# A change to a kernel

A Trainium2 kernel in raw Bass. Each change is traced through the code before it is run; then its result is given, and at the end why.

## The inputs

From the reference program:

~~~python
D_MODEL = 2048
BATCH = 1
SEQ = 256
DEPTH = 1
MEM_LEN = 256
MEM_HEADS = 4
MEM_HEAD_DIM = D_MODEL // MEM_HEADS
BLOCK_Q = 128
SB_HEADS = 8
SB_HEAD_DIM = D_MODEL // 16
SB_WIDTH = SB_HEADS * SB_HEAD_DIM
DIFF_HEADS = 8
DIFF_V_DIM = D_MODEL // 16
DIFF_QK_DIM = DIFF_V_DIM // 2
DIFF_Q_WIDTH = DIFF_HEADS * 2 * DIFF_QK_DIM
DIFF_WIDTH = DIFF_HEADS * DIFF_V_DIM
MIX_WIDTH = SB_WIDTH + DIFF_WIDTH
IN_SPLITS = (SB_WIDTH, SB_WIDTH, SB_WIDTH, DIFF_Q_WIDTH, DIFF_Q_WIDTH, DIFF_WIDTH)
IN_WIDTH = sum(IN_SPLITS)
ROPE_DIM = DIFF_QK_DIM // 4
ROPE_THETA = 500000.0
PEER_HEADS = 8
N_KEYS = 128
N_EXPERTS = N_KEYS * N_KEYS
PEER_TOPK = 16
PEER_QUERY_DIM = 256
PEER_HALF = PEER_QUERY_DIM // 2
PEER_TOKEN_BLOCK = 128
LN_EPS = 1e-5
RMS_EPS = 1e-6
DEEPNORM_ALPHA = (2 * DEPTH) ** 0.25
DEEPNORM_BETA = (8 * DEPTH) ** -0.25
kernel_name = "hybrid_stickbreak_diffattn_peer_deepnorm"
_drawn_inputs = setup_inputs
def setup_inputs(seed: int = 0) -> dict:
    key = jax.random.key(seed)
    ks = jax.random.split(key, 24)
    f32 = jnp.float32
    beta = DEEPNORM_BETA
    nrm = lambda k, shape: jax.random.normal(k, shape, dtype=f32)
    col_scale = jnp.concatenate([jnp.ones((2 * SB_WIDTH,), f32), beta * jnp.ones((SB_WIDTH,), f32),
                                 jnp.ones((2 * DIFF_Q_WIDTH,), f32), beta * jnp.ones((DIFF_WIDTH,), f32)])
    mkv_scale = jnp.concatenate([jnp.ones((D_MODEL,), f32), beta * jnp.ones((D_MODEL,), f32)])
    return {
        "x": nrm(ks[0], (BATCH, SEQ, D_MODEL)),
        "mem": nrm(ks[1], (BATCH, MEM_LEN, D_MODEL)),
        "w_in": nrm(ks[2], (DEPTH, D_MODEL, IN_WIDTH)) * (D_MODEL ** -0.5) * col_scale,
        "sb_norm_gain": 1.0 + 0.02 * nrm(ks[3], (DEPTH, SB_HEADS, SB_HEAD_DIM)),
        "df_lambda": 0.1 * nrm(ks[4], (DEPTH, 4, DIFF_QK_DIM)),
        "df_subln_gain": 1.0 + 0.02 * nrm(ks[5], (DEPTH, DIFF_V_DIM)),
        "w_o": nrm(ks[6], (DEPTH, MIX_WIDTH, D_MODEL)) * (MIX_WIDTH ** -0.5) * beta,
        "ln1_gain": 1.0 + 0.02 * nrm(ks[7], (DEPTH, D_MODEL)),
        "ln1_bias": 0.02 * nrm(ks[8], (DEPTH, D_MODEL)),
        "w_mq": nrm(ks[9], (DEPTH, D_MODEL, D_MODEL)) * (D_MODEL ** -0.5),
        "w_mkv": nrm(ks[10], (DEPTH, D_MODEL, 2 * D_MODEL)) * (D_MODEL ** -0.5) * mkv_scale,
        "w_mo": nrm(ks[11], (DEPTH, D_MODEL, D_MODEL)) * (D_MODEL ** -0.5) * beta,
        "ln2_gain": 1.0 + 0.02 * nrm(ks[12], (DEPTH, D_MODEL)),
        "ln2_bias": 0.02 * nrm(ks[13], (DEPTH, D_MODEL)),
        "w_pq": nrm(ks[14], (DEPTH, D_MODEL, PEER_HEADS * PEER_QUERY_DIM)) * (D_MODEL ** -0.5),
        "peer_sub_keys": nrm(ks[15], (DEPTH, 2, N_KEYS, PEER_HALF)) * (PEER_HALF ** -0.5),
        "peer_u": nrm(ks[16], (DEPTH, N_EXPERTS, D_MODEL)) * (D_MODEL ** -0.5),
        "peer_v": nrm(ks[17], (DEPTH, N_EXPERTS, D_MODEL)) * beta,
        "ln3_gain": 1.0 + 0.02 * nrm(ks[18], (DEPTH, D_MODEL)),
        "ln3_bias": 0.02 * nrm(ks[19], (DEPTH, D_MODEL)),
    }
def setup_inputs(seed=0):
    import zlib
    import numpy as np
    out = dict(_drawn_inputs(seed))
    spreads = {}
    factors = {'df_lambda': 3.234,
     'ln3_gain': 23.036,
     'ln3_bias': 23.541,
     'df_subln_gain': 2.676,
     'sb_norm_gain': 2.927}
    for name, (base, spread) in spreads.items():
        noise = np.random.default_rng([zlib.crc32(name.encode()), seed]).standard_normal(out[name].shape)
        drawn = base * np.exp(spread * noise) if base else spread * noise
        out[name] = __import__('jax').numpy.asarray(drawn.astype(out[name].dtype))
    for name, factor in factors.items():
        out[name] = (out[name] * factor).astype(out[name].dtype)
    return out
~~~

## The kernel

This version passes the check below. Parts that the changes do not touch are left out, as marked.

~~~python
import math
from collections import namedtuple
from contextlib import ExitStack
import concourse.bass as bass
from concourse import mybir
F32 = mybir.dt.float32
F32R = mybir.dt.float32r
U32 = mybir.dt.uint32
ALU = mybir.AluOpType
ACT = mybir.ActivationFunctionType
AX_X = mybir.AxisListType.X
P = 128
BANK = 512
# ... lines 14 to 33 left out
def layer_program(nc, x, mem, w_in, sb_gain, df_lambda, df_gain, w_o, ln1_g, ln1_b, w_mq, w_mkv,
                  w_mo, ln2_g, ln2_b, w_pq, sub_keys, peer_u, peer_v, ln3_g, ln3_b, rope, out):
    D = x.shape[2]
    NT = x.shape[1] // P
    T = NT * P
    KB = D // P
    SK = 2
    NS = KB // SK
    NP = D // BANK
    SBH, DH = sb_gain.shape[1], sb_gain.shape[2]
# ... lines 44 to 49 left out
    MH = 4
    MB = KB // MH
# ... lines 52 to 58 left out
    picked_dram = nc.dram_tensor("x2_picked_scratch", (16, D), F32, kind="Internal").ap()
    gates_by_one = gates_dram.rearrange("(e one) -> e one", one=1)
    gates_by_expert = gates_dram.rearrange("(e t) -> e t", t=T)
    with ExitStack() as ctx:
        def sb(name, cols, dt=F32):
            return ctx.enter_context(nc.sbuf_tensor(name, [P, cols], dt))
# ... lines 65 to 67 left out
        RAW, SPLIT = 8, 4
# ... lines 69 to 73 left out
        def at(name, col, cols, dt=F32):
            return nc.alloc_sbuf_tensor_at(name, [P, cols], dt, offset=base + 4 * col)
# ... lines 76 to 87 left out
        before, neg_after, neg_ones = [masks[:, n * P:(n + 1) * P] for n in range(3)]
        causal = masks[:, 3 * P:3 * P + T]
        split_ring = at("split_ring", RAW * SC, 2 * SPLIT * SC, F32R)
        def blocks(r):
            return r[:, :].rearrange("p (k t) -> p k t", k=KB)
        def rows(r):
            return r[:, :].rearrange("p (t n) -> p t n", t=NT)
        def parts(hi, lo):
            return [[r[:, k * T:(k + 1) * T] for k in range(KB)] for r in (hi, lo)]
        def mixed_rest(k):
            kind, b, hh = k // SBH, k % SBH // 2, k % 2
            c = kind * D + hh * SBW + b * T
            return p3[:, c:c + T]
        xT = memT = parts(p0, p4)
        mixedT = [parts(p1, p3)[0], [mixed_rest(k) for k in range(KB)]]
        x1T = coT = x2T = parts(p1, p3)
        mixed_lo = p3[:, :].rearrange("p (m h n) -> p m h n", m=2, h=2)
        cqT = blocks(r0)
        sb_v, df_v = rows(r2)[:, :, 0:SBW], rows(r2)[:, :, SBW:D]
        z1 = rows(r0)
        x1 = rows(r2)
        df_qk = rows(r3)
        gain_b, bias_b = r4[:, 0:D], r4[:, D:2 * D]
        x_in, mkT, x2 = rows(r5), blocks(r5), rows(r5)
        mem_in, mv, key_scores = rows(r6), rows(r6), rows(r6)
# ... lines 113 to 115 left out
        UW = KB // 2 * P
# ... lines 117 to 119 left out
        EARLY, DENSE = 2, 2
        SPREAD = SEARCHES - EARLY - DENSE
        NATIVE = 6 * DENSE
# ... lines 123 to 147 left out
        x2_back, y_out = rows(at("x2_back", 0, RC)), rows(at("y_out", RC, RC))
# ... lines 149 to 184 left out
        c_p = ta[:, 0:MH * NT * T].rearrange("p (h t m) -> p h t m", h=MH, t=NT)
        c_pT = ta[:, 2048:4096].rearrange("p (h m q) -> p h m q", h=MH, m=NT)
# ... lines 187 to 189 left out
        def search_temps(r, c):
            def f(first, cols):
                return r[:, c + first:c + first + cols]
# ... lines 193 to 210 left out
        ps = ctx.enter_context(nc.psum_tensor("ps", [P, 8, BANK], F32))
        def bank(b, n=1):
            return ps[:, b:b + n, :].rearrange("p b c -> p (b c)")
        x_landed = [sem(f"x_landed{q}") for q in range(NP)]
# ... lines 215 to 221 left out
        proj_taken = sem("proj_taken")
# ... lines 223 to 234 left out
        cs_ready, cmax_ready, cp_ready, cn_ready = sem("cs_ready"), sem("cmax_ready"), sem("cp_ready"), sem("cn_ready")
        cT_ready, cT_copied = sem("cT_ready"), sem("cT_copied")
        co_ready, co_hi, co_copied = sem("co_ready"), sem("co_hi"), sem("co_copied")
# ... lines 238 to 256 left out
        PS = 2 * NS
        IN_PAIRS = w_in.shape[2] // (2 * BANK)
        MKV0 = IN_PAIRS
        WO0 = MKV0 + w_mkv.shape[2] // (2 * BANK)
        MQ0 = WO0 + NP // 2
        MO0 = MQ0 + NP // 2
        PQ0 = MO0 + NP // 2
        BODIES = SBH // 2
        CREDIT = 2
        HELD = 3
        QUERY_LOADS = PQ0 * (PS // RAW)
        block = ctx.enter_context(nc.Block())
        @block.sync
        def _(sp):
            def load_x(qs):
                for q in qs:
                    cols = slice(q * BANK, (q + 1) * BANK)
                    sp.dma_start(x_in[:, :, cols], x_rows[:, :, cols]).then_inc(x_landed[q], 16)
            def load_pair(w, i, pair, first=False):
                for j in range(PS):
                    if not (first and j < RAW):
                        sp.wait_ge(lo_ready, pair * PS + (j + 1 - RAW))
                    cols = w[0][:, bass.ds(i * 2 * BANK + (j // NS) * BANK, BANK)]
                    src = cols.rearrange("(s k p) n -> s p k n", s=NS, p=P)[j % NS]
                    dst = raw[j % RAW].rearrange("p (k n) -> p k n", k=SK)
                    sp.dma_start(dst, src).then_inc(w_landed[j % RAW], 16)
                    if first and j == 1:
                        load_x(range(2, NP))
# ... lines 285 to 287 left out
            with sp.Fori(1, IN_PAIRS) as i:
                load_pair(w_in, i, i)
            for w, first_pair in ((w_mkv, MKV0), (w_o, WO0), (w_mq, MQ0), (w_mo, MO0)):
                with sp.Fori(0, w.shape[2] // (2 * BANK)) as i:
                    load_pair(w, i, i + first_pair)
            def load_query_weights(pair, js):
                rows_of = w_pq[0].rearrange("(m q k s) n -> m q s k n", m=2, q=4, k=KB // 2)
                for j in js:
                    sp.wait_ge(lo_ready, (PQ0 + pair) * PS + (j + 1 - RAW))
                    m, k = j % NS // 4, SK * (j % 4)
                    cols = slice((2 * pair + j // NS) * BANK, (2 * pair + j // NS + 1) * BANK)
                    for q in range(4):
                        dst = raw[j % RAW][32 * q:32 * q + 32, :].rearrange("p (k n) -> p k n", k=SK)
                        sp.dma_start(dst, rows_of[m][q][:, k:k + SK, cols]).then_inc(w_landed[j % RAW], 16)
            load_query_weights(0, range(12))
            sp.wait_ge(x_ready, 2 * NP)
            sp.dma_start(x2_dram, r5[:, :]).then_inc(spilled, 16)
            for c in range(8):
                dst = picked_dram.rearrange("t (c k s) -> t c k s", c=8, s=32)[:, c]
                sp.dma_start(dst, by_mixed(x2[P - PICKED:P, 1, :])[:, c // 4, :, c % 4]).then_inc(spilled, 16)
            load_query_weights(0, range(12, PS))
            load_query_weights(1, range(PS))
            def load_u(i, h, slot):
                src = peer_u[0][bass.ds(i * P, P), h * (D // 2):(h + 1) * (D // 2)]
                src = src.rearrange("(c r) (q x) -> q r c x", c=4, q=4)
                for q in range(4):
                    dst = u_raw[slot][32 * q:32 * q + 32, :].rearrange("p (c x) -> p c x", c=4)
                    sp.dma_start(dst, src[q]).then_inc(u_landed[slot], 16)
# ... lines 316 to 322 left out
            with sp.Fori(0, (UNITS - 8) // 6 - 0) as n:
# ... lines 324 to 345 left out
            with sp.Fori(1, NKEY // 2) as i:
# ... lines 347 to 350 left out
            for n in range(2 * NT):
                t, cols = n // 2, slice(n % 2 * D // 2, (n % 2 + 1) * D // 2)
                sp.wait_ge(y_ready, n + 1)
                sp.dma_start(out_rows[:, t, cols], y_out[:, t, cols]).then_inc(y_stored, 16)
            sp.wait_ge(y_stored, 16 * 2 * NT)
        @block.tensor
        def _(pe):
# ... lines 358 to 365 left out
            def slices(kind, js, pair, acts, par, spare):
                b0 = 2 * par
                for j in js:
                    if j % NS == 0:
                        pe.wait_ge(proj_taken, pair * 2 + j // NS + CREDIT - spare)
                    pe.wait_ge(lo_ready, pair * PS + j + 1)
                    hi, lo = w_hi[j % SPLIT], w_lo[j % SPLIT]
                    for k in range(SK):
                        kk = j % NS * SK + k
                        a_hi, a_lo = acts[0][kk], acts[1][kk]
                        first, last = kk == 0, kk == KB - 1
                        if kind == "rows":
                            for t in range(NT):
                                for n, (a, w) in enumerate(((a_hi, hi), (a_hi, lo), (a_lo, hi))):
                                    m = nc.tensor.matmul(ps[:, b0 + t, :], a[:, t * P:(t + 1) * P],
                                                         w[:, k * BANK:(k + 1) * BANK],
                                                         start=first and n == 0, stop=last and n == 2)
                        else:
                            for nb in range(4):
                                for n, (a, w) in enumerate(((a_hi, hi), (a_lo, hi), (a_hi, lo))):
                                    m = nc.tensor.matmul(ps[:, b0 + nb // 2, (nb % 2) * T:(nb % 2 + 1) * T],
                                                         w[:, k * BANK + nb * P:k * BANK + (nb + 1) * P], a,
                                                         start=first and nb % 2 == 0 and n == 0,
# ... lines 389 to 400 stand in the diff
            pe.wait_ge(consts_ready, 1)
            for g in range(8):
                if g % 2 == 0:
                    pe.wait_ge(x_landed[g // 2], 16)
                turn(x_in, g, g)
                if g == 3:
                    pe.wait_ge(turned_taken, 4)
                    slices("cols", range(2), 0, xT, 0, 1)
            slices("cols", range(2, 4), 0, xT, 0, 1)
            pe.wait_ge(turned_taken, 8)
            rest_of_pair(0, xT)
            section("cols", 1, 1, xT)
            section("rows", 2, 4, xT)
# ... lines 414 to 417 left out
            def attention_body(b, kind):
                pair = b + MKV0
                pe.wait_ge(k_staged, b + 1)
                pe.wait_ge(oT_copied, b * 2 - 1 + CREDIT)
# ... lines 422 to 428 left out
                pe.wait_ge(pT_copied, b * 2 + CREDIT)
# ... lines 430 to 435 left out
                slices(kind, range(0, 4), pair, memT, 0, 0)
                pe.wait_ge(dfT_copied, b * 2 + 2)
                pe.wait_ge(o_normed, b * 2 + CREDIT)
                pe.wait_ge(oT_copied, b * 2 + CREDIT)
# ... lines 440 to 453 left out
                slices(kind, range(4, 8), pair, memT, 0, 0)
# ... lines 455 to 469 left out
                slices(kind, range(8, 12), pair, memT, 0, 0)
                for hh in range(2):
                    pe.wait_ge(pT_copied, b * 2 + hh + 1 + CREDIT)
# ... lines 473 to 476 left out
                                     start=True, stop=False)
                    m = nc.tensor.matmul(ps[:, 6, hh * T + P:(hh + 1) * T], pT[hh][:, T:ZC],
                                         r2[:, bass.ds(v0 + D, DH)], start=False, stop=True)
                m.then_inc(do_ready, 1)
                pe.wait_ge(o_normed, b * 2 + 1 + CREDIT)
# ... lines 482 to 499 stand in the diff
                        pe.wait_ge(x_ready, first_chunk + g // 2 + chunks // 2)
                    turn(src, g, nth + g)
                    if g in (3, 7):
                        pe.wait_ge(turned_lo_ready, nth - 16 + g // 2 + 1)
                        slices("cols", range(g // 2 - 1, g // 2 + 1), pair, acts, 0, 1)
                pe.wait_ge(turned_taken, nth + 8)
                pe.wait_ge(turned_lo_ready, nth - 8)
# ... lines 507 to 530 stand in the diff
                    for m_t in range(NT):
# ... lines 532 to 539 stand in the diff
            m.then_inc(keysT_ready, 1)
            pe.wait_ge(keysT_copied, 1)
            turn_norm(x2, 24, 4, PQ0, x2T, 4)
            def key_products(pair, s):
                pe.wait_ge(proj_taken, pair * 2 + s + 1 + CREDIT)
                pe.wait_ge(ks_copied, pair * 2 + s - 2 * PQ0 + CREDIT - 1)
                for t in range(NT):
                    for n in range(4):
                        m = nc.tensor.matmul(ps[:, 4 + 2 * s + t, n * P:(n + 1) * P], pq_st[s][:, n, t * P:(t + 1) * P],
# ... lines 549 to 559 stand in the diff
                    kk = h * (KB // 2) + k
                    m = nc.tensor.matmul(ps[:, b, 0:ET], u_t[slot][:, k * P:(k + 1) * P], xw[:, kk * T:kk * T + ET],
                                         start=kk == 0, stop=kk == KB - 1)
                m.then_inc(u_used, 1)
            def split_unit(i, h, slot, b):
                def half_sums(u, halves, done):
                    for k in range(KB // 2):
                        kk = h * (KB // 2) + k
                        for n in halves:
                            m = nc.tensor.matmul(ps[:, b, 0:ET], u[:, k * P:(k + 1) * P], x2T[n][kk][:, 0:ET],
                                                 start=not done and kk == 0 and n == 0, stop=done and kk == KB - 1)
                    return m
                pe.wait_ge(u_hi_ready, i * 2 + (h + 1 - NATIVE))
                half_sums(u_hi[slot], (0, 1), False)
                pe.wait_ge(u_lo_ready, i * 2 + (h + 1 - NATIVE))
                half_sums(u_lo[slot], (0,), True).then_inc(u_used, 1)
            def plain_block(i, b):
# ... lines 577 to 589 stand in the diff
            done = NATIVE // 2 + SPREAD * PER // 2
            with pe.Fori(0, (NKEY - done) // 3) as m:
                for b in range(3):
                    split_block(m * 3 + (done + b), b)
            for i in range(NKEY - (NKEY - done) % 3, NKEY):
# ... lines 595 to 624 left out
            with pe.Fori(1, NKEY // 2 - 1) as i:
# ... lines 626 to 635 left out
        def _(act):
# ... lines 637 to 642 left out
            act.sem_inc(proj_taken, CREDIT)
            act.sem_inc(ks_copied, CREDIT)
            act.sem_inc(oT_copied, CREDIT)
            act.sem_inc(gelu_ready, HELD)
            act.sem_inc(pT_copied, CREDIT)
            def copy_turned(dst, nth, groups):
                for g in groups:
                    act.wait_ge(turned, nth + g + 1)
                    nc.scalar.activation(dst[:, g * 2 * T:(g + 1) * 2 * T], ps[:, 4 + (nth + g) % 4, :],
                                         ACT.Copy).then_inc(turned_hi, 1)
            def copy_turned_whole(dst, nth, whole_of):
                for g in range(8):
                    act.wait_ge(turned, nth + g + 1)
                    nc.scalar.activation(dst[:, g * 2 * T:(g + 1) * 2 * T], ps[:, 4 + g % 4, :], ACT.Copy)\
# ... lines 657 to 661 left out
            def split_hi(pair, js, start=False):
                for j in js:
                    nth = pair * (PS // RAW) + j // RAW + 1
                    if isinstance(pair, int) and nth > QUERY_LOADS:
                        act.wait_ge(w_landed[j % RAW], QUERY_LOADS * 16 + (nth - QUERY_LOADS) * 64)
                    else:
                        act.wait_ge(w_landed[j % RAW], nth * 16)
                    if not start:
                        act.wait_ge(w_used, pair * PS + (j + 1 - SPLIT))
                    nc.scalar.activation(w_hi[j % SPLIT], raw[j % RAW], ACT.Copy).then_inc(hi_ready, 1)
            def take(kind, dst, col, pair, s, b0):
                act.wait_ge(w_used, pair * PS + (s + 1) * NS)
                if kind == "rows":
                    nc.scalar.activation(dst[:, :, bass.ds(col, BANK)], ps[:, b0:b0 + 2, :],
                                         ACT.Copy).then_inc(proj_taken, 1)
                else:
                    nc.scalar.activation(dst[:, bass.ds(col, 2 * BANK)], bank(b0, 2), ACT.Copy).then_inc(proj_taken, 1)
            def split_pair(pair, take_panel=lambda s: None):
                for s in range(2):
                    split_hi(pair, range(4 + 8 * s, 11 + 8 * s))
                    take_panel(s)
                    split_hi(pair, [11 + 8 * s])
            def section(kind, dst, first_pair, pairs, width=BANK):
                with act.Fori(0, pairs) as i:
                    split_pair(i + first_pair,
                               lambda s: take(kind, dst, (i * 2 + s) * width, i + first_pair, s, 2 * s))
            for n in range(2):
                copy_turned(p0, 0, range(4 * n, 4 * n + 4))
                split_hi(0, range(2 * n, 2 * n + 2), start=True)
            act.wait_ge(roped, 1)
            nc.scalar.activation(lam_e, lam_s, ACT.Exp).then_inc(roped, 1)
            section("cols", r1, 0, 2, 2 * BANK)
            section("rows", sb_v, 2, 1)
            section("rows", df_qk, 3, 2)
            section("rows", df_v, 5, 1)
            copy_turned(p0, 8, range(8))
            def attention_body(b, kind):
# ... lines 699 to 702 left out
                for hh in range(2):
                    act.wait_ge(z_ready, b * 2 + hh + 1)
                    for dst, src, func, scale in ((e_z[hh], ps[:, 2 + hh, 0:ZC], ACT.Copy, SB_SCALE),
                                                  (sp_z[hh], e_z[hh], ACT.Abs, 1.0), (sp_z[hh], sp_z[hh], ACT.Exp, -1.0)):
                        steps.did(nc.scalar.activation(dst, src, func, scale=scale))
                        steps.wait()
                    nc.scalar.activation(sp_z[hh], sp_z[hh], ACT.Ln, bias=1.0).then_inc(e_ready, 1)
                    split_hi(pair, (4 + 2 * hh, 5 + 2 * hh))
# ... lines 711 to 723 left out
                dst, width = (r5, 2 * BANK) if kind == "cols" else (mv, BANK)
                i = b if kind == "cols" else b - BODIES // 2
                split_hi(pair, range(8, 11))
                take(kind, dst, i * 2 * width, pair, 0, 0)
                split_hi(pair, [11])
# ... lines 729 to 736 left out
                split_hi(pair, range(12, 16))
                act.wait_ge(do_ready, b + 1)
                for c in range(4):
                    m = nc.scalar.activation(s_t1[c // 2][:, 1, (c % 2) * P:(c % 2 + 1) * P], ps[:, 6, c * P:(c + 1) * P], ACT.Square,
                                             accum_out=dss[:, c:c + 1])
                m.then_inc(ss_ready, 1)
# ... lines 743 to 753 stand in the diff
                    steps.enter(b - first if first else b, 6)
                    attention_body(b, kind)
                steps.leave(BODIES // 2)
            with act.Fori(WO0, WO0 + NP // 2) as pair:
# ... lines 758 to 774 stand in the diff
                    .then_inc(co_hi, 1)
            for pair in range(MO0, MO0 + NP // 2):
                split_pair(pair)
            act.wait_ge(keysT_ready, 1)
            nc.scalar.activation(keysT[:, :], ps[:, 7, 0:2 * NKEY], ACT.Copy).then_inc(keysT_copied, 1)
            copy_turned_whole(p1, 24, [xw[:, g * 2 * T:(g + 1) * 2 * T] for g in range(8)])
            def copy_scores(n, tk, panels=NP):
                act.wait_ge(ks_copied, panels + CREDIT)
# ... lines 783 to 792 left out
            for i in range(NP // 2):
# ... lines 794 to 797 left out
                def take_queries(s):
                    act.wait_ge(w_used, (PQ0 + i) * PS + (s + 1) * NS)
                    if s == 0:
                        act.wait_ge(ks_copied, i * 2 + CREDIT)
                    nc.scalar.activation(pq_st[s].rearrange("p b t -> p (b t)"), bank(2 * s, 2),
                                         ACT.Copy).then_inc(proj_taken, 1)
                if i == 0:
                    split_hi(PQ0, range(4, 11))
                    take_queries(0)
                    split_hi(PQ0, [11])
                    take_scores(0)
                    copy_scores(0, tk_first, 1)
                    split_hi(PQ0, range(12, 19))
                    take_queries(1)
                    split_hi(PQ0, [19])
# ... lines 813 to 815 left out
                    split_hi(PQ0, range(20, 23))
                    gate_shares(0, tk_first)
                    split_hi(PQ0, [23])
                else:
                    split_hi(PQ0 + i, range(8, 11))
                    take_queries(0)
                    split_hi(PQ0 + i, [11])
                    take_scores(0)
                    gate_exps(1, tk_first)
                    split_hi(PQ0 + i, range(12, 16))
# ... lines 826 to 835 left out
            for m in range(DENSE):
                n = m + EARLY
                last = m == DENSE - 1
# ... lines 839 to 850 left out
            with act.Fori(0, SPREAD) as m:
                copy_scores(m + (EARLY + DENSE), tk_last)
                for b in range(PER // 2):
# ... lines 854 to 856 left out
                    if b == 5:
                        gate_exps(m + (EARLY + DENSE), tk_last)
                gate_shares(m + (EARLY + DENSE), tk_last)
            act.preload_act_table_set("gelu_and_others")
            done = NATIVE + SPREAD * PER
            with act.Fori(0, (UNITS - 4 - done) // 6) as n:
# ... lines 863 to 896 left out
            with act.Fori(1, ACTED // 2) as pair:
# ... lines 898 to 901 left out
            with act.Fori(ACTED // 2, NKEY // 2 - 1) as pair:
# ... lines 903 to 907 left out
        def _(pool):
            steps = Steps(pool, pool_step)
            pool.sem_inc(o_normed, CREDIT)
            for dst, v in ((ident, 0.0), (before, 1.0), (neg_after, -1.0), (neg_ones, -1.0), (causal, 0.0)):
                steps.did(pool.memset(dst[:, :], v))
# ... lines 913 to 936 left out
            def power(src, dst, nth):
                pool.wait_ge(ms_ready, nth)
                nc.gpsimd.tensor_tensor(dst, src, nhalf, ALU.pow).then_inc(rms_ready, 1)
# ... lines 940 to 954 left out
            pool.wait_ge(proj_taken, 2 * MKV0 + CREDIT)
            pool.wait_ge(roped, 3)
            stage(0)
            with pool.Fori(0, BODIES - 1) as b:
                attention_body(b)
            powers(BODIES - 1)
            pool.wait_ge(w_used, WO0 * PS)
            pool.dma_start(z1, x_rows).then_inc(z_landed, 16)
            for n, (g, b) in enumerate(((ln1_g, ln1_b), (ln2_g, ln2_b))):
# ... lines 964 to 980 left out
                if n == 0:
                    pool.wait_ge(cT_ready, MH)
# ... lines 983 to 986 left out
            pool.wait_ge(ks_ready, NP)
# ... lines 988 to 1026 left out
            for n in range(16):
# ... lines 1028 to 1030 left out
                dst = x2_back[:, t, q * T:(q + 1) * T].rearrange("p (k s) -> p k s", s=32)
                pool.dma_start(dst, src).then_inc(x2_landed, 16)
# ... lines 1033 to 1036 left out
        def _(dve):
# ... lines 1038 to 1041 left out
            def turned_lo(dst, nth, groups):
                for g in groups:
                    hi, lo = [r[:, g * 2 * T:(g + 1) * 2 * T] for r in dst]
# ... lines 1045 to 1047 left out
            def split_lo(pair, js):
                for j in js:
                    dve.wait_ge(hi_ready, pair * PS + j + 1)
                    nc.vector.tensor_tensor(w_lo[j % SPLIT], raw[j % RAW], w_hi[j % SPLIT].bitcast(F32),
                                            ALU.subtract).then_inc(lo_ready, 1)
            for n in range(2):
                turned_lo((p0, p4), 0, range(4 * n, 4 * n + 4))
                split_lo(0, range(2 * n, 2 * n + 2))
            dve.wait_ge(small_landed, 64)
            for n in range(2):
                steps.did(nc.vector.tensor_tensor(lam_pr, lam_in[:, 2 * n * QD:(2 * n + 1) * QD],
                                                  lam_in[:, (2 * n + 1) * QD:(2 * n + 2) * QD], ALU.mult))
# ... lines 1060 to 1063 left out
            steps.did(nc.vector.tensor_scalar(dfg[:, :], dfg[:, :], 1.0 - LAMBDA_INIT, None, ALU.mult))
# ... lines 1065 to 1067 left out
            with dve.Fori(0, IN_PAIRS - 1) as pair:
                split_lo(pair, range(4, 20))
            split_lo(IN_PAIRS - 1, range(4, 8))
            dve.wait_ge(proj_taken, 10 + CREDIT)
# ... lines 1072 to 1074 left out
            for t in range(NT):
# ... lines 1076 to 1078 left out
                steps.did(nc.vector.tensor_tensor(both, part, cos_t, ALU.mult))
                steps.did(nc.vector.tensor_tensor(cross[:, :, 0:HR], part[:, :, HR:ROT], sin_t[:, :, 0:HR], ALU.mult))
                steps.did(nc.vector.tensor_tensor(cross[:, :, HR:ROT], part[:, :, 0:HR], sin_t[:, :, HR:ROT], ALU.mult))
# ... lines 1082 to 1085 left out
            split_lo(IN_PAIRS - 1, range(8, 20))
# ... lines 1087 to 1089 left out
            def rms_norm(b, nth, src_bank, sums, root, gain_of, dst):
                dve.wait_ge(ss_ready, nth)
                nc.vector.tensor_scalar(sums, sums, 1.0 / DH, RMS_EPS, ALU.mult, ALU.add).then_inc(ms_ready, 1)
                dve.wait_ge(rms_ready, nth)
                for c in range(4):
                    m = nc.vector.scalar_tensor_tensor(out=dst[:, c, :], in0=ps[:, src_bank, c * P:(c + 1) * P],
                                                       scalar=root[:, c:c + 1], in1=gain_of(c // 2),
                                                       op0=ALU.mult, op1=ALU.mult)
                m.then_inc(o_normed, 1)
            def attention_body(b):
                pair = b + MKV0
                for hh in range(2):
# ... lines 1102 to 1105 left out
                    nc.vector.tensor_tensor(diag_of(sp_z[hh]), diag_of(sp_z[hh]), before2, ALU.mult)\
                        .then_inc(sp_ready, 1)
                    split_lo(pair, (4 + 2 * hh, 5 + 2 * hh))
# ... lines 1109 to 1120 left out
                nc.vector.tensor_scalar(nmx, mx, -DF_SCALE, None, ALU.mult).then_inc(smax_ready, 1)
# ... lines 1122 to 1124 left out
                for hh in range(2):
                    dve.wait_ge(wexp_out, b * 2 + hh + 1)
                    nc.vector.tensor_tensor(diag_of(sp_z[hh]), diag_of(sp_z[hh]), before2, ALU.mult)\
# ... lines 1128 to 1130 left out
                chain(nc.vector.tensor_scalar(c2, rsum, neg_lam, None, ALU.mult))
                for hh in range(2):
                    p2 = (s_t0[:, 2 * hh + 1, :], s_t1[hh][:, 1, :])
                    p1 = (s_t0[:, 2 * hh, :], s_t1[hh][:, 0, :])
                    for n in range(2):
                        c = 4 * n + 2 * hh
                        steps.did(nc.vector.tensor_scalar(p2[n], p2[n], c2[:, c + 1:c + 2], None, ALU.mult))
                    steps.wait()
                    for n in range(2):
                        c = 4 * n + 2 * hh
                        m = nc.vector.scalar_tensor_tensor(out=p1[n], in0=p1[n], scalar=rsum[:, c:c + 1], in1=p2[n],
                                                           op0=ALU.mult, op1=ALU.add)
                    m.then_inc(pw_ready, 1)
                split_lo(pair, range(8, 12))
                rms_norm(b, b * 2 + 1, 7, ss, rs, lambda hh: sbg[:, bass.ds((b * 2 + hh) * DH, DH)], sb_n)
# ... lines 1146 to 1153 stand in the diff
                                        ps[:, src_bank, :].rearrange("p (h t) -> p h t", h=2),
                                        p1[:, bass.ds(b * 2 * T + kind * SBH * T, 2 * T)].bitcast(F32)
                                        .rearrange("p (h t) -> p h t", h=2), ALU.subtract).then_inc(oT_copied, 1)
            with dve.Fori(0, BODIES) as b:
                steps.enter(b, 17)
                attention_body(b)
            steps.leave(BODIES)
            def residual(z, x_old, first_pair):
                with dve.Fori(0, NP // 2) as i:
                    steps.enter(i, 2)
                    for s in range(2):
                        q = i * 2 + s
                        cols = bass.ds(q * BANK, BANK)
# ... lines 1167 to 1173 stand in the diff
                        for t in range(NT):
                            m = nc.vector.bn_stats(small[:, bass.ds(q * 6 + (65 + t * NP * 6), 6)], z[:, t, cols])
                        steps.did(m)
                steps.leave(NP // 2)
            def norm(z, dst, nth):
# ... lines 1179 to 1184 left out
                for q in range(NP):
                    cols = slice(q * BANK, (q + 1) * BANK)
                    for t in range(NT):
                        for c, mixed in mixed_parts(q) if nth else [(cols, None)]:
                            out, z_in, gain = dst[:, t, cols], z[:, t, c], gain_b[:, c]
                            if nth:
                                out = by_mixed(dst[:, t])[:, q // 2, :, mixed]
                                z_in, gain = [a.rearrange("p (k s) -> p k s", k=KB // 2) for a in (z_in, gain)]
                            m = nc.vector.scalar_tensor_tensor(out=out, in0=z_in, scalar=mvar[:, t, 0:1], in1=gain,
                                                               op0=ALU.subtract, op1=ALU.mult)
# ... lines 1195 to 1197 left out
                    for t in range(NT):
                        steps.wait(but=NT - 1 - t)
                        now, bias = dst[:, t, cols], bias_b[:, cols]
                        if nth:
                            now, bias = [by_mixed(a)[:, q // 2, :, 2 * (q % 2):2 * (q % 2) + 2] for a in (dst[:, t], bias_b)]
                        m = nc.vector.scalar_tensor_tensor(out=now, in0=now, scalar=rstd[:, t:t + 1], in1=bias,
                                                           op0=ALU.mult, op1=ALU.add)
                    m.then_inc(x_ready, 1)
            dve.wait_ge(z_landed, 16)
            residual(z1, z1, WO0)
# ... lines 1208 to 1226 stand in the diff
                nc.vector.tensor_tensor(lo, ps[:, 4 + g % 4, :], hi.bitcast(F32), ALU.subtract).then_inc(co_copied, 1)
            residual(x1, x1, MO0)
            norm(x1, x2, 1)
            def turn_unit(u, slot, nth, held=True):
                dve.wait_ge(u_landed[slot], nth * 64)
                if held:
                    dve.wait_ge(u_used, u - (US - 1))
                nc.vector.transpose(u_t[slot][:, :].rearrange("p (k c r) -> p c k r", k=KB // 2, c=4),
                                    u_raw[slot][:, :].rearrange("p (c k s) -> p c k s", c=4, k=KB // 2)).then_inc(u_turned, 1)
# ... lines 1236 to 1239 left out
            def search(n, tk, gap):
# ... lines 1241 to 1281 left out
                steps.did(nc.vector.tensor_tensor(tk.hot_v.rearrange("p (n i j) -> p n i j", n=2, i=TOPK),
                                                  tk.hot.rearrange("p (n i j) -> p n i j", n=2, i=TOPK),
                                                  tk.ixf.rearrange("p (n j) -> p n j", n=2).unsqueeze(2)
                                                  .to_broadcast([P, 2, TOPK, TOPK]), ALU.mult))
# ... lines 1286 to 1288 left out
                steps.did(nc.vector.scalar_tensor_tensor(out=tk.idxf, in0=tk.picked[:, 0:16], scalar=float(NKEY),
                                                         in1=tk.picked[:, 16:32], op0=ALU.mult, op1=ALU.add))
# ... lines 1291 to 1293 left out
                nc.vector.tensor_scalar(idx_all[:, bass.ds(n * TOPK, TOPK)], tk.idxf, float(T), token[:, bass.ds(n, 1)],
                                        ALU.mult, ALU.add).then_inc(idx_ready, 1)
            GROUPS = 13
            split_lo(PQ0, range(4, 13))
            for n in range(EARLY):
                def rest_between(k):
                    steps.wait()
                    if k % 2 == 1:
                        split_lo(PQ0, [13 + 8 * n + k // 2])
                dve.wait_ge(sc_ready, n + 1)
                search(n, tk_first, rest_between)
                split_lo(PQ0, [20 + 8 * n])
            split_lo(PQ0, range(13 + 8 * EARLY, 2 * PS))
# ... lines 1307 to 1309 left out
            for m in range(DENSE):
                def turn_between(k):
# ... lines 1312 to 1315 left out
                    elif m == DENSE - 1 and k in (12, 14):
# ... lines 1317 to 1325 left out
            def spread_search(m, tk):
                for k in range(PER - 15):
                    turn_and_lo(k, m)
                turn_and_lo(PER - 15, m, lambda: dve.wait_ge(sc_ready, m + (EARLY + DENSE + 1)))
                search(m + (EARLY + DENSE), tk, lambda k: turn_and_lo(PER - 15 + k, m, steps.wait))
            with dve.Fori(0, SPREAD) as m:
# ... lines 1332 to 1338 left out
            with dve.Fori(0, (UNITS - 4 - done) // 6) as n:
# ... lines 1340 to 1347 left out
            def scale(i, b):
                dve.wait_ge(g_landed[b], i // 2 * 16 + 16 if isinstance(i, int) else i * 8 + (16 - 8 * b))
                now = E[:, bass.ds(i * ET, ET)]
                nc.vector.tensor_tensor(now, now, g_ring[b][:, 0:ET], ALU.mult).then_inc(e_scaled, 1)
# ... lines 1352 to 1365 left out
            def dot_quarter(n):
# ... lines 1367 to 1372 left out
                m = nc.vector.tensor_tensor_reduce(lines[c % 3][:, part], lines[c % 3][:, part], x2_lines[:, part],
                                                   1.0, 0.0, ALU.mult, ALU.add, line_quarter[:, n:n + 1])
                if q == 3:
                    m.then_inc(line_used, 1)
            def add_quarter(n):
# ... lines 1378 to 1386 left out
                if c == 0:
                    m = nc.vector.tensor_scalar(line_sum[:, part], lines[slot][:, part], line_dot[:, 0:1], None, ALU.mult)
                else:
                    m = nc.vector.scalar_tensor_tensor(out=line_sum[:, part], in0=lines[slot][:, part],
                                                       scalar=line_dot[:, c:c + 1], in1=line_sum[:, part],
                                                       op0=ALU.mult, op1=ALU.add)
                if q == 3:
                    m.then_inc(line_used, 1)
            for i in range(NKEY):
# ... lines 1396 to 1405 left out
                if i == ACTED + 2:
                    dve.wait_ge(line_acted, 1)
                    dve.wait_ge(pick_landed, 2 * GROUPED * 16)
                    nc.vector.tensor_tensor(line_dot, line_act, line_gate, ALU.mult).then_inc(line_weighed, 1)
            for t in range(NT):
# ... lines 1411 to 1413 left out
                chunk = [slice(q * BANK, (q + 1) * BANK) for q in range(NP)]
                for q in range(NP + 1):
                    if q < NP:
                        steps.did(nc.vector.scalar_tensor_tensor(out=y_out[:, t, chunk[q]], in0=x2_back[:, t, chunk[q]], scalar=ALPHA,
                                                                 in1=ps[:, 4 * t + q, :], op0=ALU.mult, op1=ALU.add))
                    if q > 0:
                        steps.wait(but=int(q < NP))
# ... lines 1421 to 1426 left out
                for c in halves_of:
                    steps.did(nc.vector.scalar_tensor_tensor(out=y_out[:, t, c], in0=y_out[:, t, c], scalar=mvar[:, t, 0:1],
                                                             in1=gain3_b[:, c], op0=ALU.subtract, op1=ALU.mult))
                dve.wait_ge(rstd_ready, 3 + t)
                for n, c in enumerate(halves_of):
                    steps.wait(but=1 - n)
                    nc.vector.scalar_tensor_tensor(out=y_out[:, t, c], in0=y_out[:, t, c], scalar=rstd[:, t:t + 1],
                                                   in1=bias3_b[:, c], op0=ALU.mult, op1=ALU.add).then_inc(y_ready, 1)
# ... lines 1435 to 1444 left out
def kernel(**inputs):
# ... lines 1446 to 1450 left out
    _, tokens, width = inputs["x"].shape
    arrays["rope_dram"] = rope_table(tokens, inputs["df_lambda"].shape[2] // 4)
    args = [nc.dram_tensor(n, a.shape, mybir.dt.from_np(a.dtype), kind="ExternalInput").ap()
            for n, a in arrays.items()]
    out = nc.dram_tensor("out_dram", (1, tokens, width), F32, kind="ExternalOutput").ap()
    layer_program(nc, *args, out)
    return run(nc, [arrays], core_ids=[0]).results[0]["out_dram"]
~~~

## The check

Each version is built for the chip and then run in the instruction-level simulator with its race detector on. The run must end, and the outputs must be finite and agree with the reference within bounds. A version can fail by a data race, a semaphore race, a deadlock, NaN or inf, wrong values, a read of memory that it has not written, or a refusal by the build. The simulator fills memory that was never written with NaN and refuses most reads of bytes that still belong to an earlier tile.

## Change 1, to the kernel above

~~~diff
--- before.py
+++ after.py
@@ -389,12 +389,12 @@
                                                          stop=last and nb % 2 == 1 and n == 2,
                                                          skip_group_check=True)
                     m.then_inc(w_used, 1)
-            def panel(kind, s, pair, acts):
-                slices(kind, range(s * NS, (s + 1) * NS), pair, acts, s, 1)
-            def section(kind, first_pair, pairs, acts):
+            def panel(kind, s, pair, acts, flip=0):
+                slices(kind, range(s * NS, (s + 1) * NS), pair, acts, s ^ flip, 1)
+            def section(kind, first_pair, pairs, acts, flip=0):
                 with pe.Fori(first_pair, first_pair + pairs) as pair:
                     for s in range(2):
-                        panel(kind, s, pair, acts)
+                        panel(kind, s, pair, acts, flip)
             def rest_of_pair(pair, acts):
                 slices("cols", range(4, NS), pair, acts, 0, 1)
                 panel("cols", 1, pair, acts)
@@ -482,18 +482,18 @@
                 for c in range(4):
                     m = nc.tensor.transpose(ps[:, 2, c * P:(c + 1) * P], sb_n[:, c, :], ident[:, :])
                 m.then_inc(oT_ready, 1)
-                slices(kind, range(12, 16), pair, memT, 0, 0)
+                slices(kind, range(12, 15), pair, memT, 0, 0)
                 pe.wait_ge(o_normed, b * 2 + 2 + CREDIT)
                 for c in range(4):
                     m = nc.tensor.transpose(ps[:, 7, c * P:(c + 1) * P], df_n[:, c, :], ident[:, :])
                 m.then_inc(oT_ready, 1)
+                slices(kind, range(15, 16), pair, memT, 0, 0)
             with pe.Fori(0, BODIES // 2) as b:
                 attention_body(b, "cols")
             with pe.Fori(BODIES // 2, BODIES) as b:
                 attention_body(b, "rows")
             pe.wait_ge(oT_copied, 2 * BODIES + CREDIT)
-            pe.wait_ge(proj_taken, 2 * WO0 + CREDIT)
-            section("rows", WO0, NP // 2, mixedT)
+            section("rows", WO0, NP // 2, mixedT, flip=1)
             def turn_norm(src, nth, first_chunk, pair, acts, chunks):
                 for g in range(8):
                     if g % chunks == 0:
@@ -507,24 +507,27 @@
             turn_norm(x1, 16, 0, MQ0, x1T, 2)
             rest_of_pair(MQ0, x1T)
             section("cols", MQ0 + 1, NP // 2 - 1, x1T)
-            pe.wait_ge(proj_taken, 2 * MO0 + CREDIT)
-            for h in range(MH):
+            def cross_scores(h):
+                pe.wait_ge(proj_taken, 2 * MO0 - int(h < MH - 1) + CREDIT)
                 for t in range(NT):
                     for kb in range(MB):
                         m = nc.tensor.matmul(ps[:, 4 + h, t * T:(t + 1) * T], cqT[:, h * MB + kb, t * P:(t + 1) * P],
                                              mkT[:, h * MB + kb, :], start=kb == 0, stop=kb == MB - 1)
                 m.then_inc(cs_ready, 1)
-            for h in range(MH):
+            def turn_shares(h):
                 pe.wait_ge(cn_ready, h + 1)
+                if h == 0:
+                    pe.wait_ge(proj_taken, 2 * MO0 - 1 + CREDIT)
                 for m_t in range(NT):
                     for t in range(NT):
                         m = nc.tensor.transpose(ps[:, h, m_t * T + t * P:m_t * T + (t + 1) * P],
                                                 c_p[:, h, t, m_t * P:(m_t + 1) * P], ident[:, :])
                 m.then_inc(cT_ready, 1)
-            for g in range(KB // 2):
-                if g % (MB // 2) == 0:
-                    pe.wait_ge(cT_copied, g // (MB // 2) + 1)
-                if g >= 4:
+            def cross_values(g):
+                pe.wait_ge(cT_copied, g // (MB // 2) + 1)
+                if g < 4:
+                    pe.wait_ge(cp_ready, g + 1)
+                else:
                     pe.wait_ge(co_copied, g - 3)
                 for n in range(2):
                     blk = 2 * g + n
@@ -532,8 +535,24 @@
                         m = nc.tensor.matmul(ps[:, 4 + g % 4, n * T:(n + 1) * T], mv[:, m_t, blk * P:(blk + 1) * P],
                                              c_pT[:, blk // MB, m_t, :], start=m_t == 0, stop=m_t == NT - 1)
                 m.then_inc(co_ready, 1)
-            pe.wait_ge(co_copied, KB // 2)
-            section("rows", MO0, NP // 2, coT)
+            for h in range(MH - 1):
+                cross_scores(h)
+            turn_shares(0)
+            cross_scores(MH - 1)
+            turn_shares(1)
+            turn_shares(2)
+            for g in range(KB // 2):
+                if g == 2:
+                    turn_shares(3)
+                cross_values(g)
+            for pair in range(MO0, MO0 + NP // 2):
+                for s in range(2):
+                    if pair == MO0 and s == 0:
+                        for j in range(NS):
+                            pe.wait_ge(co_copied, j + 1)
+                            slices("rows", [j], pair, coT, 1, 1)
+                    else:
+                        panel("rows", s, pair, coT)
             pe.wait_ge(keys_landed, 16)
             for n in range(2):
                 m = nc.tensor.transpose(ps[:, 7, n * P:(n + 1) * P], keys_in[:, n * NKEY:(n + 1) * NKEY], ident[:, :])
@@ -549,11 +568,15 @@
                                              keysT[:, (n % 2) * NKEY:(n % 2 + 1) * NKEY], start=True, stop=True)
                 m.then_inc(ks_ready, 1)
             for pair in range(PQ0, PQ0 + NP // 2):
-                slices("cols", range(4 if pair == PQ0 else 0, NS), pair, x2T, 0, 1)
+                if pair > PQ0:
+                    slices("cols", range(1), pair, x2T, 0, 1)
+                    key_products(pair - 1, 1)
+                    slices("cols", range(1, NS), pair, x2T, 0, 1)
+                else:
+                    slices("cols", range(4, NS), pair, x2T, 0, 1)
                 slices("cols", range(8, 10), pair, x2T, 1, 1)
                 key_products(pair, 0)
                 slices("cols", range(10, 16), pair, x2T, 1, 1)
-                key_products(pair, 1)
             def native_unit(i, h, slot, b):
                 pe.wait_ge(u_turned, i * 2 + (h + 1))
                 for k in range(KB // 2):
@@ -577,13 +600,14 @@
                 pe.wait_ge(gelu_ready, i + 1)
                 for h in range(2):
                     native_unit(i, h, (2 * b + h) % US, b)
+                    if i == 0 and h == 0:
+                        key_products(PQ0 + NP // 2 - 1, 1)
             def split_block(i, b):
                 pe.wait_ge(gelu_ready, i + 1)
                 for h in range(2):
                     split_unit(i, h, (2 * b + h) % US, b)
-            with pe.Fori(0, DENSE) as m:
-                for b in range(3):
-                    plain_block(m * 3 + b, b)
+            for i in range(3 * DENSE):
+                plain_block(i, i % 3)
             with pe.Fori(0, SPREAD) as m:
                 for b in range(PER // 2):
                     split_block(m * (PER // 2) + (NATIVE // 2 + b), b % 3)
@@ -743,11 +767,11 @@
                 act.wait_ge(oT_ready, b * 2 + 1)
                 nc.scalar.activation(p1[:, bass.ds(b * 2 * T, 2 * T)], ps[:, 2, :], ACT.Copy).then_inc(oT_hi, 1)
                 split_hi(pair, range(16, 19))
-                take(kind, dst, i * 2 * width + width, pair, 1, 0)
-                split_hi(pair, [19])
                 act.wait_ge(oT_ready, b * 2 + 2)
                 nc.scalar.activation(p1[:, bass.ds(b * 2 * T + SBH * T, 2 * T)], ps[:, 7, :],
                                      ACT.Copy).then_inc(oT_hi, 1)
+                take(kind, dst, i * 2 * width + width, pair, 1, 0)
+                split_hi(pair, [19])
             act.preload_act_table_set("natural_log_exp_and_others")
             for first, kind in ((0, "cols"), (BODIES // 2, "rows")):
                 with act.Fori(first, first + BODIES // 2) as b:
@@ -758,17 +782,23 @@
                 split_pair(pair)
             copy_turned_whole(p1, 16, whole)
             section("cols", r0, MQ0, NP // 2, 2 * BANK)
-            for h in range(MH):
+            def share_exps(h):
                 act.wait_ge(cmax_ready, h + 1)
                 for t in range(NT):
                     n = 2 * h + t
                     m = nc.scalar.activation(c_p[:, h, t, :], ps[:, 4 + h, t * T:(t + 1) * T], ACT.Exp,
                                              bias=nmx[:, n:n + 1], scale=M_SCALE, accum_out=dsum[:, n:n + 1])
                 m.then_inc(cp_ready, 1)
-            for h in range(MH):
+            def copy_shares(h):
                 act.wait_ge(cT_ready, h + 1)
                 nc.scalar.activation(c_pT[:, h, :, :], ps[:, h, :].rearrange("p (m q) -> p m q", m=NT),
                                      ACT.Copy).then_inc(cT_copied, 1)
+            for h in range(MH - 1):
+                share_exps(h)
+            copy_shares(0)
+            share_exps(MH - 1)
+            for h in range(1, MH):
+                copy_shares(h)
             for g in range(KB // 2):
                 act.wait_ge(co_ready, g + 1)
                 nc.scalar.activation(p1[:, g * 2 * T:(g + 1) * 2 * T], ps[:, 4 + g % 4, :], ACT.Copy)\
@@ -1146,8 +1176,9 @@
                 split_lo(pair, range(12, 16))
                 rms_norm(b, b * 2 + 2, 6, dss, drs, lambda hh: dfg[:, :], df_n)
                 mixed_rests(b, 0, 2)
-                split_lo(pair, range(16, 20))
+                split_lo(pair, range(16, 19))
                 mixed_rests(b, 1, 7)
+                split_lo(pair, [19])
             def mixed_rests(b, kind, src_bank):
                 dve.wait_ge(oT_hi, b * 2 + kind + 1)
                 nc.vector.tensor_tensor(mixed_lo[:, kind, :, bass.ds(b * T, T)],
@@ -1167,7 +1198,7 @@
                         split_lo(i + first_pair, range(4 + 8 * s, 11 + 8 * s))
                         dve.wait_ge(w_used, (i + first_pair) * PS + (s + 1) * NS)
                         nc.vector.scalar_tensor_tensor(out=z[:, :, cols], in0=x_old[:, :, cols], scalar=ALPHA,
-                                                       in1=ps[:, 2 * s:2 * s + 2, :], op0=ALU.mult,
+                                                       in1=ps[:, 2 - 2 * s:4 - 2 * s, :], op0=ALU.mult,
                                                        op1=ALU.add).then_inc(proj_taken, 1)
                         split_lo(i + first_pair, [11 + 8 * s])
                         dve.wait_ge(proj_taken, i * 2 + (2 * first_pair + s + 1 + CREDIT))
@@ -1208,19 +1239,24 @@
             norm(z1, x1, 0)
             with dve.Fori(MQ0, MQ0 + NP // 2) as pair:
                 split_lo(pair, range(4, 20))
-            for h in range(MH):
+            def cross_max(h):
                 dve.wait_ge(cs_ready, h + 1)
                 chain(nc.vector.tensor_reduce(mx[:, 2 * h:2 * h + 2], ps[:, 4 + h, :].rearrange("p (t m) -> p t m", t=NT),
                                               AX_X, ALU.max))
                 nc.vector.tensor_scalar(nmx[:, 2 * h:2 * h + 2], mx[:, 2 * h:2 * h + 2], -M_SCALE, None,
                                         ALU.mult).then_inc(cmax_ready, 1)
-            for h in range(MH):
+            def cross_shares(h):
                 dve.wait_ge(cp_ready, h + 1)
                 chain(nc.vector.reciprocal(rsum[:, 2 * h:2 * h + 2], dsum[:, 2 * h:2 * h + 2]))
                 for t in range(NT):
                     m = nc.vector.tensor_scalar(c_p[:, h, t, :], c_p[:, h, t, :], rsum[:, 2 * h + t:2 * h + t + 1], None,
                                                 ALU.mult)
                 m.then_inc(cn_ready, 1)
+            cross_max(0)
+            for h in range(1, MH):
+                cross_max(h)
+                cross_shares(h - 1)
+            cross_shares(MH - 1)
             for g in range(KB // 2):
                 hi, lo = [r[:, g * 2 * T:(g + 1) * 2 * T] for r in (p1, p3)]
                 dve.wait_ge(co_hi, g + 1)
~~~

### Trace

1. Inventory, in diff order.
 - PE `panel`/`section`: new `flip`; the panel goes to parity `s ^ flip`, banks 2·par and 2·par+1.
 - PE attention: slice 15 moves behind the second transpose (bank 7).
 - w_o section: `flip=1`, and the full `proj_taken` wait is removed.
 - Cross attention: split into `cross_scores`, `turn_shares`, `cross_values`, with changed waits on `proj_taken`, `cp_ready` and `cT_copied`.
 - w_mo: the first panel is fed slice by slice at parity 1, and the others go through `panel("rows", s, pair, coT)`.
 - `key_products(pair, 1)` is deferred by one slice; the last goes into `plain_block(0)`; the DENSE loop is unrolled.
 - ACT: the second oT copy moves before `take`; exps and share copies interleave.
 - DVE: `split_lo` 19 moves after `mixed_rests`; `residual` reads banks `2 - 2 * s:4 - 2 * s`; max and shares interleave.

2. Constants: D=2048, KB=16, SK=2, NS=8, PS=16, NP=4, CREDIT=2, BODIES=4. For panel p = 2·pair+s with spare 1, the wait is `proj_taken >= p+1`, so panels through p-2 are taken. Alternating bank pairs make that enough; two consecutive panels in one bank pair would need p+2 or another wait that proves the earlier panel taken.

3. Attention tail: can it deadlock? PE runs slices 12 to 14, giving `w_used` = 16·pair+15. ACT `split_hi` 16 to 18 needs +13, +14, +15, all reached. ACT then waits `oT_ready` 2b+2, which PE raises after `o_normed` 2b+2+CREDIT. DVE raises that in its second `rms_norm`, before either `mixed_rests`. PE runs slice 15, whose lo half was made by `split_lo(pair, range(12, 16))`. ACT `take` at +16 follows, then split 19, and DVE split 19 comes after it. The circle is open at every link.

4. w_o, p = 2·WO0. Banks 2 and 3 are written while the last attention panel in banks 0 and 1 may be untaken. Bank 2 was last read by `mixed_rests(b, 0, 2)`, covered by `pe.wait_ge(oT_copied, 2 * BODIES + CREDIT)`. Bank 3 held the scores that ACT copies to `e_z[1]` before its later oT copies; those reach PE through `oT_hi` and `oT_copied`. For s=1, banks 0 and 1, the wait is 2·WO0+2, so the attention panel is taken. `residual` reads 2:4 for s=0 and 0:2 for s=1, matching `flip=1`.

5. Could DVE increment `proj_taken` before ACT's last take, so that the wrong increment meets the wait? DVE's read needs `w_used` = 16·WO0+8, hence w_o slice 3, whose lo half comes from split 19. ACT issues split 19 after the take, on a strict FIFO queue. The increments stay in order.

6. Cross scores. `cqT` head h is four blocks of 256 columns, exactly one w_mq panel of 1024. Heads 0 to 2 wait 2·MO0+1, so three panels are taken; head 3 waits 2·MO0+2. `turn_shares(0)` and `(1)` write banks 0 and 1, free since the last w_mq panel sits in 2 and 3; `(2)` follows head 3's wait.

7. Order across engines: PE needs `cn_ready` 1; DVE does max 0, max 1, shares 0, the last needing `cp_ready` 1 from ACT's first exps. Head 3's max needs `cs_ready` 4, issued by PE after `turn_shares(0)`. ACT's `copy_shares(0)` needs only `cT_ready` 1. No cycle. In `cross_values`, g<4 waits `cp_ready` g+1, so bank 4+g has been read by the exps, and by the max before them. g=2 needs `cT_copied` 2, head 1. Covered.

8. w_mo first panel: p = 2·MO0, parity 1, banks 2 and 3. Each slice j reads coT blocks 2j and 2j+1, and `co_copied` j+1 covers group j. Shares in banks 2 and 3 were copied before the values that use them. `residual` s=0 reads 2:4, agreeing.

9. w_mo second panel: `panel("rows", s, pair, coT)` with s=1 and default flip=0 gives `1 ^ 0` = 1, again banks 2 and 3. Is the first panel taken by then? The wait is `proj_taken >= 2*MO0 + 1 + 1`, which ACT's last w_mq take already satisfied; the first panel's take would raise it to 2·MO0+3. `lo_ready` does not hold PE either: DVE does `split_lo(..., range(4, 11))` before reading the first panel, so lo halves of slices 8, 9 and 10 exist. PE leaves slice 7, which raises `w_used` to 16·MO0+8, and starts slice 8 with start=True in banks 2 and 3. The same `w_used` value releases DVE's read of `ps[:, 2:4, :]`. Nothing orders the read and the overwrite. The Trainium skill's PSUM page says a TensorE write and a VectorE access on one bank and quadrant must be guarded by semaphore.

10. The consequence continues. For s=1 DVE reads `ps[:, 0:2, :]`, which still holds transposed shares of heads 0 and 1 instead of the projection. Pair MO0+1, s=0 writes banks 0 and 1 at wait 2·MO0+3, reached once the first panel is taken, so it can also collide with that read. DVE then reads 2:4 for it. Values would be wrong even with lucky timing.

11. PEER part: for pair > PQ0, `key_products(pair - 1, 1)` waits 2·pair+2, satisfied after the previous pair's second take, which ACT does not tie to the new slice 0. The final one sits after unit 0 and so behind `u_turned` 1; whether DVE turns unit 0 before needing the last scores is decided in left-out lines. `plain_block(i, i % 3)` keeps the old block and bank numbering.

12. Weighing: parity in w_mo disagrees with `residual` in three of four panels. The first encounter is DVE's read of banks 2 and 3 against PE's next panel, unordered on any schedule and released by the same semaphore value. It comes before output comparison and before the PEER lines. The forecast is a data race on PSUM; wrong values stand second.

Verdict before the run: it fails with a data race (chance of passing: 3 in 100).

### Result

The version failed with a data race.

~~~text
PsumBankConflict: PSUM bank conflict (core 0): DVE READ(ps) and the earlier PE WRITE(ps) both use PSUM bank 2, partitions 0-31, and nothing orders them: the earlier instruction is PE instruction #4315 and engine DVE is only synchronized with PE instructions through #4312.
Prior Instruction I-4779 :  PE Matmult out=[dt.float32@ps_set+1024:[[4096, 128], [1, 512]]] in=[dt.float32r@split_ring_67_set:[[8192, 128], [1, 512]], dt.float32r@parts3_58_set:[[4096, 128], [1, 128]]] start_tensor_calc=False stop_tensor_calc=False tile_size=(128, 128) tile_position=(0, 0) 
Current Instruction I-11084 : DVE TensorScalarPtr out=[dt.float32@region2_51_set:R[DVE_tmp_11082][[4096, 128], [2048, 2], [1, 512]]] in=[dt.float32@region2_51_set:R[DVE_tmp_11082][[4096, 128], [2048, 2], [1, 512]], 1.189207115002721, dt.float32@ps_set+1024:[[4096, 128], [1, 1024]]] op0=AluOpType.mult reverse0=False op1=AluOpType.add reverse1=False apply_transpose=False is_tensor_scalar_addr=False is_scalar_tensor_tensor=True is_tensor_tensor_scan=False negate_second_output=False  update:S[proj_taken]++1
~~~

## Trying a fix

Step 9 found this fault: PE #4315 writes bank 2 for the second w_mo panel, while the DVE read at `ps_set+1024`, ordered only through #4312, is the first panel's `residual`. The call `panel("rows", s, pair, coT)` must pass `flip` 1, matching DVE's banks.

~~~diff
--- before.py
+++ after.py
@@ -553,5 +553,5 @@
                             slices("rows", [j], pair, coT, 1, 1)
                     else:
-                        panel("rows", s, pair, coT)
+                        panel("rows", s, pair, coT, flip=1)
             pe.wait_ge(keys_landed, 16)
             for n in range(2):
~~~

The w_mo panels then go to banks 2-3, 0-1, 2-3, 0-1, as `residual` reads them, and in pair MO0+1 `proj_taken` at p+1 frees each bank pair. Banks 0 and 1 were emptied by the share copies behind `cT_copied`. The last panel in banks 0-1 is read before `x_ready` lets `turn_norm` proceed. The remaining risk is the deferred `key_products`, whose partners stand partly in left-out lines; a second fault there is possible but less likely. Chance of passing: 85 in 100.

The patched version passed the check.

The run confirms the cause and the one-argument patch, which was not run on a chip. It cures the fault: all four w_mo panels now use the banks that `residual` reads. The patch adds no wait and gives up nothing of the change: the first w_mo panel still starts slice by slice behind `co_copied`, and, as before the change, one panel may be read out while the next is written to the other bank pair. The other hunks were run only together, so none is proven alone, the deferred `key_products` included.

## Why change 1 failed

The rule, from the PSUM page of the Trainium skill, is that accesses by two engines to one bank and quadrant must be ordered by a semaphore. Before the change, `section("rows", MO0, NP // 2, coT)` alternated banks 0–1 and 2–3, as `residual` did with `2 * s:2 * s + 2`, so a wait that leaves one panel untaken was enough.

A chip would be harmed. The PSUM page reports `PSUM_COLLISION` and wrong data for such overlap, and even without overlap s=1 reads banks 0–1, which that panel never wrote.

The trace in hindsight. The forecast of a data race was right, and step 9 decided it. Step 10's second fault, stale shares in banks 0 and 1 read for s=1, follows from the same missing `flip`, and the patched version does not have it. Step 11 left open whether DVE turns unit 0 before it needs the last scores, which rests on left-out lines; the patched version keeps that code and ran to its end, so the check found no deadlock there. Steps 3 to 8 are likewise consistent with that pass, which settles nothing about a chip. Step 4 could not see every use of bank 3 in the attention body.

To carry over. When a change swaps which PSUM banks alternate panels use, list the banks of every panel on the writer and on the reader, special first panel and default argument included, and check that a wait one panel short never meets two consecutive panels in one bank pair, unless another wait proves the earlier panel taken.
